# A change to a kernel

A Trainium2 kernel in Tile. Each change is traced through the code before it is run; then its result is given, and at the end why.

## The inputs

From the reference program:

~~~python
D_MODEL = 1024
BATCH = 1
SEQ = 1024
DEPTH = 1
RET_HEADS = 4
RET_DK = 256
RET_DV = 512
RET_CHUNK = 128
RET_QK_W = RET_HEADS * RET_DK
RET_V_W = RET_HEADS * RET_DV
ATT_GROUPS = ((128, 1), (512, 4), (2048, 16))
N_ATT_GROUPS = len(ATT_GROUPS)
ATT_HEADS_PER_GROUP = 4
ATT_HEAD_DIM = 128
ATT_GROUP_W = ATT_HEADS_PER_GROUP * ATT_HEAD_DIM
N_ATT_HEADS = N_ATT_GROUPS * ATT_HEADS_PER_GROUP
REL_BUCKETS = 32
REL_MAX_DIST = 2048
D_FF = 4 * D_MODEL
N_BRANCHES = 2
RMS_EPS = 1e-6
GN_EPS = 1e-5
ROPE_BASE = 10000.0
IN_SIZES = ([RET_QK_W, RET_QK_W, RET_V_W, RET_V_W]
            + [ATT_GROUP_W] * (3 * N_ATT_GROUPS)
            + [D_MODEL] * N_BRANCHES)
IN_COLS = sum(IN_SIZES)
IN_OFFSETS = [sum(IN_SIZES[:i + 1]) for i in range(len(IN_SIZES) - 1)]
kernel_name = "hybrid_retention_dilated_attn_block"
_drawn_inputs = setup_inputs
def setup_inputs(seed: int = 0) -> dict:
    key = jax.random.key(seed)
    ks = jax.random.split(key, 18)
    nrm = jax.random.normal
    f32 = jnp.float32
    return {
        "x": nrm(ks[0], (BATCH, SEQ, D_MODEL), f32),
        "c": nrm(ks[1], (BATCH, D_MODEL), f32),
        "w_ada": nrm(ks[2], (DEPTH, D_MODEL, 6 * D_MODEL), f32) * D_MODEL ** -0.5,
        "b_ada": nrm(ks[3], (DEPTH, 6 * D_MODEL), f32) * 0.02,
        "norm1_g": 1.0 + 0.02 * nrm(ks[4], (DEPTH, D_MODEL), f32),
        "w_in": nrm(ks[5], (DEPTH, D_MODEL, IN_COLS), f32) * D_MODEL ** -0.5,
        "rel_bias": nrm(ks[6], (REL_BUCKETS, N_ATT_HEADS), f32) * 0.5,
        "ret_gn_g": 1.0 + 0.02 * nrm(ks[7], (DEPTH, RET_V_W), f32),
        "ret_gn_b": 0.02 * nrm(ks[8], (DEPTH, RET_V_W), f32),
        "w_ret_out": nrm(ks[9], (DEPTH, RET_V_W, D_MODEL), f32) * RET_V_W ** -0.5,
        "w_att_out": nrm(ks[10], (DEPTH, ATT_GROUP_W, D_MODEL), f32) * ATT_GROUP_W ** -0.5,
        "w_o": nrm(ks[11], (DEPTH, D_MODEL, D_MODEL), f32) * D_MODEL ** -0.5,
        "norm2_g": 1.0 + 0.02 * nrm(ks[12], (DEPTH, D_MODEL), f32),
        "w_ff1": nrm(ks[13], (DEPTH, D_MODEL, D_FF), f32) * D_MODEL ** -0.5,
        "w_ff2": nrm(ks[14], (DEPTH, D_FF, D_MODEL), f32) * D_FF ** -0.5,
        "norm_f_g": 1.0 + 0.02 * nrm(ks[15], (D_MODEL,), f32),
    }
def setup_inputs(seed=0):
    import zlib
    import numpy as np
    out = dict(_drawn_inputs(seed))
    spreads = {}
    factors = {'norm1_g': 5.291,
     'ret_gn_g': 21.418,
     'ret_gn_b': 21.525,
     'norm2_g': 13.749,
     'norm_f_g': 21.063,
     'rel_bias': 14.762}
    for name, (base, spread) in spreads.items():
        noise = np.random.default_rng([zlib.crc32(name.encode()), seed]).standard_normal(out[name].shape)
        drawn = base * np.exp(spread * noise) if base else spread * noise
        out[name] = __import__('jax').numpy.asarray(drawn.astype(out[name].dtype))
    for name, factor in factors.items():
        out[name] = (out[name] * factor).astype(out[name].dtype)
    return out
~~~

## The kernel

This version passes the check below. Parts that the changes do not touch are left out, as marked.

~~~python
import itertools
import math
from contextlib import ExitStack
import numpy as np
import concourse.bass as bass
import concourse.tile as tile
from concourse import mybir
from concourse._compat import with_exitstack
F32 = mybir.dt.float32
F32R = mybir.dt.float32r
AF = mybir.ActivationFunctionType
ALU = mybir.AluOpType
AX = mybir.AxisListType
P = 128
# ... lines 15 to 21 left out
DFF = 4096
# ... lines 23 to 44 left out
class Steps:
# ... lines 46 to 49 left out
    def mark(self):
        self.marks.append(sum(len(loads) for loads, _, _ in self.steps))
    def add(self, body, loads=(), manual=False):
        self.steps.append((list(loads), body, manual))
    def run(self, pre):
# ... lines 55 to 70 left out
        def prepare(s, room, only=False):
# ... lines 72 to 74 left out
            while len(results[s]) < len(loads):
                prep = loads[len(results[s])][1]
                if getattr(prep, "weight", False):
# ... lines 78 to 84 left out
                results[s].append(prep(raws.pop(state["used"])))
# ... lines 86 to 99 left out
        for s, (loads, body, manual) in enumerate(self.steps):
# ... lines 101 to 103 left out
            if manual == "late":
# ... lines 105 to 111 left out
def block_kernel(ctx, tc, io, stop=None, dbg=None):
# ... lines 113 to 130 left out
    def ps_mm(name):
        return PS["p"].tile([P, 2, 512], F32, tag="mm", bufs=2, name=name)
# ... lines 133 to 149 left out
    def split_w(raw):
        hi = whl.tile([P, 1024], F32R, tag="wh", name=raw.name + "h")
        lo = whl.tile([P, 1024], F32R, tag="wl", name=raw.name + "l")
        nc.scalar.copy(hi, raw)
# ... lines 154 to 161 left out
            nc.tensor.matmul(o, wh, xl, start=False, stop=False, skip_group_check=skip)
        for o, (xh, xl) in zip(outs, xs):
            nc.tensor.matmul(o, wh, xh, start=False, stop=last, skip_group_check=skip)
    def wk(w, k):
        return w[0][:, k * P:(k + 1) * P], w[1][:, k * P:(k + 1) * P]
    ORDER = ("11", "s1", "s3", "s2", "12", "22", "s4")
    OPERAND = {"11": "11", "12": "21", "s1": "t1", "s2": "t2", "s3": "t3", "22": "t4", "s4": "22"}
    BANK = {"11": 0, "12": 0, "s1": 1, "s4": 1, "s2": 2, "s3": 3, "22": 3}
    class Blocks:
        def __init__(self, name, operands, slots, kept, place, sums, temps, out):
            self.name, self.x, self.slots, self.kept = name, operands, slots, kept
            self.place, self.sums, self.temps, self.out = place, sums, temps, out
            self.raw, self.w, self.ps, self.t, self.s = {}, {}, {}, {}, {}
            self.low = None
        def prep(self, *items):
            for q, n in items:
                b11, b12 = self.raw[q, 1][:, :512], self.raw[q, 1][:, 512:]
                b21, b22 = self.raw[q, 2][:, :512], self.raw[q, 2][:, 512:]
                if self.low and self.low[:2] == (q, {"s2": "s1", "s4": "s2"}.get(n)):
                    self.flush()
                if n[0] == "s":
                    if n == "s1":
                        self.s[q] = self.sums(f"{self.name}s{q}")
                    src = self.s[q][:, int(n == "s3")]
                    x, y = {"s1": (b21, b22), "s2": (src, b11), "s3": (b21, b11), "s4": (src, b12)}[n]
                    nc.vector.tensor_add(src, x, y)
                else:
                    src = {"11": b11, "12": b12, "22": b22}[n]
                kind = self.slots.pop(0)
                t = self.place(kind, f"{self.name}w{q}{n}")
                nc.scalar.copy(t[:, :512], src)
                self.flush()
                self.low = q, n, t, src
                self.w[q, n] = t, kind
        def flush(self):
            if self.low:
                _, _, t, src = self.low
                self.low = None
                nc.vector.tensor_sub(t[:, 512:], src, fv(t[:, :512]))
        def mm(self, q, n, ms=range(4)):
            if self.low and self.low[:2] == (q, n):
                self.flush()
            bank = BANK[n]
            ps = self.ps.setdefault(q, [None] * 4)
            if ps[bank] is None:
                ps[bank] = ps_s(f"{self.name}p{q}{bank}")
            t, kind = self.w[q, n]
            for m in ms:
                mm3([ps[bank]], (t[:, m * P:m * P + P], t[:, 512 + m * P:512 + m * P + P]), [self.x[OPERAND[n], m]],
                    m == 0 and n not in ("12", "s4", "22"), m == 3, True)
            if ms[-1] == 3 and self.kept(kind):
                self.slots.append(kind)
# ... lines 214 to 223 stand in the diff
                self.out(q, "22", v, d)
            elif n == "12":
                self.out(q, "11", a)
            elif n == "22":
                self.out(q, "21", c, u)
            elif n == "s4":
                self.out(q, "12", u, d)
        def run(self, items, sums, before=lambda q, n: None, after=lambda q, n: None, ahead=(), rate=lambda q: 9):
            items_ahead = lambda i: i + 1 < len(items) and items[i + 1][1] in ahead
            for i, (q, n) in enumerate(items):
                before(q, n)
                self.mm(q, n)
                if n in ahead:
                    self.post(q, n)
                for _ in range(min(rate(q), len(sums))):
                    if len(self.slots) < 2:
                        break
                    self.prep(sums.pop(0))
                if not items_ahead(i):
                    self.flush()
                if n not in ahead:
                    self.post(q, n)
                after(q, n)
    r0 = ExitStack()
    right0 = r0.enter_context(tc.tile_pool(name="right0", bufs=1, side="right"))
    cb = right0.tile([P, 1024], F32, name="cb")
    hpool_ctx = ExitStack()
    hpool = hpool_ctx.enter_context(tc.tile_pool(name="hpool", bufs=1))
    hh = [hpool.tile([P, S], F32R, name=f"hh{k}") for k in range(NK)]
    hl = [hpool.tile([P, S], F32R, name=f"hl{k}") for k in range(NK)]
    def halves(h, l):
        return [(h[:, :512], l[:, :512]), (h[:, 512:], l[:, 512:])]
    hx = [halves(hh[k], hl[k]) for k in range(NK)]
    decay = right0.tile([P, H * C], F32, name="decay")
    cs = right0.tile([P, 2, S], F32, name="cossin")
    x_ctx = ExitStack()
    xpool = x_ctx.enter_context(tc.tile_pool(name="xpool", bufs=1, reuse_waits="tile"))
    def x4(name, dt=F32):
        return xpool.tile([P, 1024], dt, tag="x", bufs=26, name=name)
    xt = [x4(f"xt{k}") for k in range(NK)]
    rb1 = x4("rb1")
    onehot = [x4("onehot0"), x4("onehot1")]
    rows = [x4("rows"), onehot[1][:, 384:]]
    brow_d = [dram.tile([12, 384], F32, name=f"browd{g}") for g in range(3)]
    bias_d = [[dram.tile([P, 384], F32, name=f"biasd{g}_{a}") for a in range(4)] for g in range(3)]
    early = {}
    def early_load(k):
        for i in (SC1 + k, SH1 + k):
            early[i] = x4(f"em{i}")
            nc.sync.dma_start(early[i], io["w_ada"][i])
        nc.sync.dma_start(xt[k], io["xT"][k])
# ... lines 275 to 342 left out
    def bias_rows(g):
        ps = ps_s(f"pb{g}")[:12, :384]
        nc.tensor.matmul(ps, rel[:33], bias_cut(onehot, g)[:33], start=True, stop=True)
        r = bias_cut(rows, g)[:12]
        nc.scalar.copy(r, ps)
# ... lines 348 to 357 left out
    def mod_prep(i):
        def prep(raw):
            nc.vector.scalar_tensor_tensor(raw, raw, 1.0, cb, op0=ALU.mult, op1=ALU.mult,
                                           accum_out=mods[:, i:i + 1])
            nc.vector.tensor_add(mods[:, i:i + 1], mods[:, i:i + 1], vec[:, VC_BADA + i:VC_BADA + i + 1])
        return prep
# ... lines 364 to 379 left out
    def proj_mm(ps, w, ks=range(NK)):
# ... lines 381 to 413 left out
    WN = ("11", "12", "22", "s1", "s2", "s3", "s4")
    wv_d = {n: [dram.tile([P, 1024], F32, name=f"wrv{n}{j}") for j in range(4)] for n in WN}
    ws_d = {n: [dram.tile([P, 1024], F32, name=f"wro{n}{j}") for j in range(4)] for n in WN}
    WB = {"s1": 2, "s3": 2, "11": 0, "12": 1, "22": 3}
    copies = [(d, src, n, j) for d, src in ((wv_d, "w_rv"), (ws_d, "w_ret_out"))
              for ns in (("s1", "s3"), ("11",), ("12",), ("22",)) for j in range(4) for n in ns]
    def copy_block():
        if copies:
            d, src, n, j = copies.pop(0)
            nc.sync.dma_start(d[n][j], io[src][WB[n], j])
            if n == "s3":
                quarter_sums(d, io[src], j)
    def quarter_sums(d, src, j):
        s1, s2, s3, s4 = (d[f"s{i}"][j] for i in (1, 2, 3, 4))
        def add(out, x):
            nc.gpsimd.dma_start(out, x, accum_op=ALU.add, max_dma_last_dim=8192)
        add(s1, src[3, j])
        add(s3, src[0, j])
        nc.gpsimd.dma_start(s2, s1)
        add(s2, src[0, j])
        nc.gpsimd.dma_start(s4, s2)
# ... lines 435 to 478 left out
    def jit_qk(i):
# ... lines 480 to 487 left out
        nc.scalar.copy(t[:, 0], src)
# ... lines 489 to 498 left out
    def s_kt(i):
# ... lines 500 to 503 left out
        ps = ps_s(f"sT{h}{c}")
# ... lines 505 to 519 left out
        nc.scalar.copy(sm, ps[:, :C])
        nc.vector.tensor_add(sm, sm, ps[:, C:2 * C])
        nc.vector.tensor_mul(sm, sm, decay[:, h * C:(h + 1) * C])
        nc.scalar.copy(smh, sm)
# ... lines 524 to 535 left out
    def on_T(h, c):
        po = ps_s(f"oT{h}{c}", (P, 4, P))
        on = hd["o", h, c]
        if c == 0:
            hd["on", h] = [etile(f"on{h}{e}") for e in range(4)]
        for e in range(4):
            nc.tensor.transpose(po[:, e, :], on[:, e * P:(e + 1) * P], ident)
        for e in range(4):
            nc.scalar.copy(hd["on", h][e][:, c * C:(c + 1) * C], po[:, e, :])
# ... lines 545 to 555 left out
    def chunk(h, c, ahead, w=None):
# ... lines 557 to 571 left out
        if c < NC - 1:
            kh, kl = hd["k", g]
            for i in range(2):
                kv = ps_s(f"kv{h}{c}{i}")
                mm3([kv], (kh[:, i, :], kl[:, i, :]), [(vh, vl)], True, True)
                kvs.append(kv)
# ... lines 578 to 580 left out
        for i, kv in enumerate(kvs):
            if g == 0:
                nc.scalar.copy(sh[:, i, :], kv)
# ... lines 584 to 600 left out
        for i in range(2) if g == 0 else ():
            nc.scalar.copy(st[:, i, :], kvs[i])
        if g > 0 and c < NC - 1:
            for i in range(2):
                nc.scalar.copy(sh[:, i, :], st[:, i, :])
# ... lines 606 to 619 left out
        on = p.tile([P, DV], F32, tag="on", bufs=1, name=f"onm{h}{c}")
# ... lines 621 to 633 left out
    def av_k(g, k, w):
# ... lines 635 to 648 left out
        for c in range(NC) if k == NK - 1 else ():
# ... lines 650 to 652 left out
            nc.scalar.copy(o, av[g][c])
            nc.sync.dma_start(va_d[g][c * C:(c + 1) * C], o)
    def split_first(raw):
        hi = whl.tile([P, 1024], F32R, tag="wh", name=raw.name + "h")
        lo = whl.tile([P, 1024], F32R, tag="wl", name=raw.name + "l")
        nc.scalar.copy(hi, raw)
        first["lows"].append(lambda: nc.vector.tensor_sub(lo, raw, fv(hi)))
        return hi, lo
    split_first.weight = True
    def av_first(kk):
        def body(ahead, w):
            for k in (2 * kk, 2 * kk + 1):
                if k == 0:
                    for j, rb in enumerate(first["rb"]):
                        nc.scalar.copy(rb1[:, 512 * j:512 * j + 512], rb)
# ... lines 668 to 702 left out
    def sums_of_h(name, ms=range(4)):
        low = None
        for m in ms:
# ... lines 706 to 718 left out
            else:
                r = o0
                nc.vector.scalar_tensor_tensor(r, o0, sh, o1, op0=ALU.add, op1=ALU.subtract)
            if name != "t4":
                t = x4(f"xa{name}{m}", F32R)
                XA[name, m] = t[:, :512], t[:, 512:]
            if low:
                nc.vector.tensor_sub(low[0], low[1], fv(low[2]))
            hi, lo = XA[name, m]
            nc.scalar.copy(hi, r)
            low = lo, r, hi
        nc.vector.tensor_sub(low[0], low[1], fv(low[2]))
    def av_step(g, kk):
        def body(w):
            if (g, kk) == (1, 0):
                for m in range(4):
                    nc.sync.dma_start(h12_d[m][:, 0], fv(hh[2 * m][:, 512:]))
                    nc.sync.dma_start(h12_d[m][:, 1], fv(hl[2 * m][:, 512:]))
                sh = mods[:, SH1:SH1 + NK].rearrange("p (m j) -> p m j", j=2)
                nc.vector.tensor_sub(dsh1, sh[:, :, 0], sh[:, :, 1])
            for k in (2 * kk, 2 * kk + 1):
                av_k(g, k, w)
            if g == 1 and kk < 3:
                sums_of_h(("t1", "t3", "t2")[kk])
            if (g, kk) == (1, 3):
                a_load(0, 1)
                a_load(0, 2)
            if (g, kk) == (2, 1):
                BA.prep((0, "11"), (0, "s1"))
            if (g, kk) == (2, 2):
                a_load(1, 1)
                a_load(1, 2)
                BA.prep((0, "s3"), (0, "s2"))
        return body
    r_pairs = [("r", t, h) for h in range(H) for t in "qk"]
    a_pairs = [("a", g, p) for p in range(2) for g in range(3)]
    g_pairs = [("g", i) for i in range(len(GATES) // 2)]
    PAIRS = [{"r": r_pairs, "a": a_pairs, "g": g_pairs}[i].pop(0) for i in "rargrargrargrargaa"]
    NA = len(PAIRS)
    OA = {}
    def a_load(q, part):
        pair = PAIRS[q]
        src = io[{"g": "w_gate2", "a": "w_aq"}.get(pair[0]) or f"w_r{pair[1]}"]
        i = 2 * pair[1] + pair[2] if pair[0] == "a" else pair[-1]
        if q == 0 or q % 2 == 0 and part == 2:
            r = x4(f"wa{q}{part}")
        else:
            r = wraw.tile([P, 1024], F32, tag="raw", name=f"wa{q}{part}")
        nc.sync.dma_start(r, src[2 * i + part - 1])
        BA.raw[q, part] = r
    def a_place(kind, name):
        return x4(name, F32R) if kind == "x" else whl.tile([P, 1024], F32R, tag=kind, name=name)
# ... lines 771 to 779 stand in the diff
            OA[q] = [x4(f"qa{q}{i}") for i in range(2)]
        i, t = int(n[0]) - 1, int(n[1]) - 1
        o, view = OA[q][i][:, 512 * t:512 * t + 512], lambda z: z
        if pair[0] == "a" and pair[1] == 1:
            o = OA[q][i].rearrange("p (r n i) -> p r n i", r=4, n=2)[:, :, t, :]
            view = lambda z: z.rearrange("p (i r) -> p r i", r=4)
        elif pair[0] == "a" and pair[1] == 2:
            o = OA[q][i].rearrange("p (r i) -> p r i", r=8)[:, :, 64 * t:64 * t + 64]
            view = lambda z: z.rearrange("p (i r) -> p r i", r=8)
        f = AF.Sigmoid if pair[0] == "g" else AF.Copy
        if y is None:
            nc.scalar.activation(o, view(x), f)
        else:
            (nc.vector.tensor_add if n == "12" else nc.vector.tensor_sub)(o, view(x), view(y))
            if pair[0] == "g":
                nc.scalar.activation(o, o, f)
        if n in ("12", "21"):
            if pair[0] == "g":
                dst = gate_d[GATES[2 * pair[1] + i]]
            elif pair[0] == "a":
                dst = aq_d[pair[2], pair[1], i]
            else:
                return
            nc.sync.dma_start(dst, OA[q][i])
    def rotate(q):
        _, t, h = PAIRS[q]
        u, v = BA.t[q]
        for hf in range(2):
            hs = slice(512 * hf, 512 * hf + 512)
            x1, x2, cos, sin = OA[q][0][:, hs], OA[q][1][:, hs], cs[:, 0, hs], cs[:, 1, hs]
            for f, o, x, y in ((nc.vector.tensor_mul, u, x2, sin), (nc.vector.tensor_mul, v, x1, sin),
                               (nc.vector.tensor_mul, x1, x1, cos), (nc.vector.tensor_mul, x2, x2, cos),
                               (nc.vector.tensor_sub, x1, x1, u), (nc.vector.tensor_add, x2, x2, v)):
                f(o, x, y)
                yield
        for i in range(2):
            nc.sync.dma_start(qk_d[h][:, 2 * (t == "k") + i], OA[q][i])
    gate_d = [dram.tile([P, S], F32, name=f"gated{i}") for i in range(16)]
    BA = Blocks("qa", XA, ["x"] * 4 + ["wh", "wl"] * 3, lambda kind: True, a_place, a_two, a_temps, a_out)
    def queries_keys(ahead):
        for _ in range(4):
            copy_block()
        sums = [(q, n) for q in range(NA) for n in ORDER][4:]
        def before(q, n):
            if n == ORDER[0] and q + 2 < NA:
                for part in (1, 2):
                    a_load(q + 2, part)
        turns = []
        def after(q, n):
            if q == 0 and n in ("11", "s1"):
                sums_of_h("t4", (0, 1) if n == "11" else (2, 3))
            if q == 0 and n == "22":
                gn_signs()
            if n in ("s1", "s2", "12"):
# ... lines 834 to 836 left out
            if n == ORDER[-1] and PAIRS[q][0] == "r":
                while turns:
                    drain(turns.pop())
                turns.append(rotate(q))
            if q == NA - 1 and n in ("s1", "s4"):
# ... lines 842 to 845 left out
        BA.run([(q, n) for q in range(NA) for n in ORDER], sums, before, after, ("s2",), lambda q: 1 if q == 0 else 2)
# ... lines 847 to 849 left out
    VPLAN = {"11": ("11", 1, "a"), "12": ("21", 1, "b"), "s1": ("t1", 1, "c"), "s2": ("t2", -1, "a"),
             "s3": ("t3", -1, "a"), "22": ("t4", -1, "a"), "s4": ("22", 1, "c")}
    VSEQ = [(hp, n) for hp in range(2) for n in VPLAN]
    V = {"post": []}
# ... lines 854 to 872 left out
    def v_mm(i, p):
        hp, n = VSEQ[i]
        x, _, bank = VPLAN[n]
        new = n in ("11", "12", "s1")
# ... lines 877 to 882 left out
    def v_post(i, p):
        hp, n = VSEQ[i]
        ps = V["ps", VPLAN[n][2], p]
# ... lines 886 to 888 left out
        if n in ("11", "s2"):
            nc.scalar.copy(r1, ps)
            return
        if n == "s1":
# ... lines 893 to 902 left out
        else:
            src, dst = {"12": (r1, r1), "s3": (r2, r2), "s4": (r1, r2)}[n]
            (nc.vector.tensor_sub if n == "s3" else nc.vector.tensor_add)(dst, src, ps)
            nc.scalar.copy(t[:, 0], dst)
            nc.vector.tensor_sub(t[:, 1], dst, fv(t[:, 0]))
        blk = {"12": "11", "s4": "12", "s3": "22", "22": "21"}[n]
        nc.sync.dma_start(v_d[2 * hp + int(blk[0]) - 1][:, p + 4 * (int(blk[1]) - 1)], fv(t))
    def values(ahead):
        last = len(VSEQ) - 1
        for i, (hp, n) in enumerate(VSEQ):
            if i + 2 <= last:
                v_load(i + 2)
            for p in range(4):
                v_mm(i, p)
                if V["post"]:
                    v_post(*V["post"].pop())
                V["post"].append((i, p))
# ... lines 920 to 937 left out
        v_post(*V["post"].pop())
# ... lines 939 to 1023 left out
    def q_prep(pair, g, a):
        def prep(raw):
            hi, lo = ring(f"qh{pair}{g}{a}"), ring(f"ql{pair}{g}{a}")
            nc.scalar.mul(hi, raw, QSCALE)
            nc.vector.scalar_tensor_tensor(lo, raw, QSCALE, fv(hi), op0=ALU.mult, op1=ALU.subtract)
            A["q", g, a] = (hi, lo)
        return prep
    def k_split(pair, g, a, ps):
        hi, lo = ring(f"kh{pair}{g}{a}"), ring(f"kl{pair}{g}{a}")
        src, h_, l_ = by_blocks(ps, g), shaped(hi, g), shaped(lo, g)
        nc.scalar.copy(h_, src)
        nc.vector.tensor_sub(l_, src, fv(h_))
        A["k", g, a] = (hi, lo)
    def scores_gen(pair, g, a):
# ... lines 1038 to 1041 left out
        for bank in SB[g]:
# ... lines 1043 to 1045 left out
            for blk in bank:
# ... lines 1047 to 1049 left out
                cols.append((col, n))
# ... lines 1051 to 1102 left out
    def v_split(pair, g, low=True):
        for j in range(2):
            lo = A["l", g, j]
            hi = v_tile(pair, g, j, "vh")
            nc.scalar.copy(hi, fv(lo))
# ... lines 1108 to 1172 left out
    PT = {
# ... lines 1174 to 1178 left out
    def pv_tr(pair, g, a, bank):
# ... lines 1180 to 1186 left out
        nc.scalar.copy(ph[:, :n], pt[:, :n])
        nc.vector.tensor_sub(pl[:, :n], pt[:, :n], fv(ph[:, :n]))
        return ph, pl
    def pv_mm(g, a, bank, pt, acc, seen):
        ph, pl = pt
        runs = []
        for i, (q, half, k) in enumerate(bank):
            if runs and runs[-1][2] == k and q == runs[-1][1] + runs[-1][3] and q % 4 != 0:
                runs[-1][3] += 1
            else:
                runs.append([i, q, k, 1])
# ... lines 1198 to 1207 left out
    def pv_end(pair, g, a, acc):
        f = flat(acc)
        sumt = A["P", 0, a][:, :1024]
        if g == 0:
            nc.scalar.copy(sumt, f)
        else:
            t = A["P", g, a][:, :1024]
            nc.scalar.copy(t, f)
# ... lines 1216 to 1218 left out
        if g == 2:
# ... lines 1220 to 1222 left out
            nc.scalar.copy(ah, sumt)
            nc.vector.tensor_sub(al, sumt, fv(ah))
            A["att", h] = (ah, al)
    def pv(pair, *groups):
        items = [(g, a, bank) for g in groups for a in range(2) for bank in PT[g]]
        accs = {}
        queue = []
        def mm(g, a, bank, pt):
            if (g, a) not in accs:
                accs[g, a] = (ps_mm(f"pv{pair}{g}{a}"), set())
            pv_mm(g, a, bank, pt, *accs[g, a])
            if bank is PT[g][-1]:
                pv_end(pair, g, a, accs[g, a][0])
                return True
            return False
        for item in items:
            if item[2] is PT[item[0]][0]:
                del A["scaled", item[0], item[1]]
            queue.append((*item, pv_tr(pair, *item)))
            yield item is items[2]
            if len(queue) == 3:
                yield mm(*queue.pop(0))
        for item in queue:
            yield mm(*item)
# ... lines 1247 to 1290 left out
    def cover_step(pair, n):
        i = COVER[pair][n]
        def body(*args):
# ... lines 1294 to 1319 left out
            if n < 3:
                nc.vector.tensor_copy(t[:, :512], ps[:, 0])
                nc.scalar.copy(t[:, 512:], ps[:, 1])
                raw_gates.append((i, t))
# ... lines 1324 to 1333 left out
    for pair in range(2):
        for i, (g, a) in enumerate(combos):
            steps.add(att_step(pair, i),
                      [wsplit(io["w_ak"][g * 4 + 2 * pair + a])] +
                      ([(aq_d[pair, *combos[i - 1]], q_prep(pair, *combos[i - 1]))] if i > 0 else []),
                      manual=("late" if pair else True) if i == 0 else False)
        for n in range(len(COVER[pair])):
            more = [(aq_d[pair, *combos[-1]], q_prep(pair, *combos[-1]))] if n == 0 else []
            steps.add(cover_step(pair, n), more + [wsplit(io["w_gate"][len(COVER[0]) * pair + n])], manual={2: True, 3: "late"}.get(n, False))
    G = {}
    gate_ctx = ExitStack()
    mh_ctx = ExitStack()
    def gate_step(ahead, w):
        while sums_left:
            result_sum()
        ps = ps_mm("gate9")
# ... lines 1350 to 1353 left out
        G["p"] = gate_ctx.enter_context(tc.tile_pool(name="gates", bufs=1, side="right", reuse_waits="tile"))
        t = G["p"].tile([P, S], F32, tag="g1", bufs=8, name="g11")
        nc.scalar.activation(t, flat(ps), AF.Sigmoid)
        G[1, 1] = t
# ... lines 1358 to 1361 left out
        G[b, j] = G["p"].tile([P, S], F32, tag=f"g{b}", bufs=8, name=f"g{b}{j}")
        nc.sync.dma_start(G[b, j], gate_d[8 * b + j])
    steps.add(gate_step, [wsplit(io["w_gate"][len(COVER[0] + COVER[1])])], manual="late")
    def open_mh():
        hpool_ctx.close()
        G["mh"] = mh_ctx.enter_context(tc.tile_pool(name="mh", bufs=1, reuse_waits="tile"))
        nc.vector.scalar_tensor_tensor(a2, mods[:, SC2:SC2 + NK], 1.0, vec[:, VC_N2:VC_N2 + NK],
                                       op0=ALU.add, op1=ALU.mult)
        G["mp"] = mh_ctx.enter_context(tc.tile_pool(name="mp", bufs=1, reuse_waits="tile"))
# ... lines 1371 to 1374 left out
    def k4_mm(ps, w, f, xs, ks=range(4)):
# ... lines 1376 to 1401 left out
    RPLAN = {"11": ("11", -1, "a"), "s1": ("t1", 1, "c"), "s2": ("t2", 1, "a"), "s4": ("22", 1, "c"),
             "s3": ("t3", -1, "a"), "12": ("21", 1, "b"), "22": ("t4", -1, "a")}
    RSEQ = [(n, c) for n in RPLAN for c in range(2)]
    Q = {"ps": {}, "post": [], "last": [], "todo": []}
# ... lines 1406 to 1419 left out
    def r_low(*now):
        Q["last"].append(now)
# ... lines 1422 to 1447 left out
    def r_w(i, s):
        lo, hi = Q["w", i, s], r_place(i, "h", s)
        nc.scalar.copy(hi, fv(lo))
        r_low(lo, hi, 1.0)
        Q["w", i, s] = hi, lo
    def r_mm(i, p):
        n, c = RSEQ[i]
        bank = RPLAN[n][2]
        new = n in ("11", "s1", "12") and c == 0
# ... lines 1457 to 1462 left out
    def r_post(n, p):
        ps = Q["ps", RPLAN[n][2], p]
        if n == "11":
            Q["r", 2 * p] = G["p"].tile([P, S], F32, tag="g0", bufs=8, name=f"ret{2 * p}")
        if n == "s1":
# ... lines 1468 to 1471 left out
        dst = {"11": e[:, :512], "12": e[:, :512], "s2": e[:, 512:], "s4": e[:, 512:]}.get(n)
        if n[0] == "s" and n in ("s1", "s3"):
            dst = o[:, 512:]
        if n in ("11", "s1", "s2"):
            nc.scalar.copy(dst, ps)
        else:
            (nc.vector.tensor_add if n == "12" else nc.vector.tensor_sub)(dst, dst, ps)
    def r_gate_load(blk):
        for j in range(2):
            t = G["mp"].tile([P, 2, 512], F32, tag="rl", bufs=2, name=f"ga{blk}{j}")
# ... lines 1482 to 1490 left out
            nc.vector.scalar_tensor_tensor(ga, Q["ps", "a", p], -1.0, ga, op0=ALU.mult, op1=ALU.mult)
# ... lines 1492 to 1496 left out
    def r_split(blk, p):
# ... lines 1498 to 1504 left out
        nc.scalar.copy(hi, m)
        nc.vector.tensor_sub(lo, m, fv(hi))
        G["m", i, hf] = hi, lo
    DONE = {"s4": "12", "s3": "22", "12": "11"}
    def ret_out(ahead):
        banks(True)
        for p in range(4):
            Q["ps", "c", p] = ps_s(f"roc{p}")
        for i, (n, c) in enumerate(RSEQ):
            if i + 2 < len(RSEQ):
                r_w_load(i + 2)
            if i + 3 < len(RSEQ):
                r_x_load(i + 3)
            blk = {6: "12", 9: "22", 11: "11", 13: "21"}.get(i)
            if blk:
                r_gate_load(blk)
            for p in range(4):
                r_mm(i, p)
                if Q["post"]:
                    r_post(*Q["post"].pop())
                if c == 1:
                    Q["post"].append((n, p))
                if p < 2 and i + 1 < len(RSEQ):
                    r_w(i + 1, p)
                elif p > 1 and i + 2 < len(RSEQ):
                    r_x(i + 2, p - 2)
                if p == 3 or i >= len(RSEQ) - 2:
                    r_flush()
                if c == 0 and i > 0 and RSEQ[i - 1][0] in DONE:
                    r_final(DONE[RSEQ[i - 1][0]], p)
                if i == len(RSEQ) - 1:
                    if p < 2:
                        r_split("11", 2 * p)
                        r_split("11", 2 * p + 1)
                    if p > 0:
                        r_final("21", p - 1)
                    if p == 1:
                        ahead(1)
            if i == len(RSEQ) - 2:
                for f in (1, 3, 5, 7):
                    x1_load(f)
        for f in (0, 2, 4, 6):
            x1_load(f)
        r_final("21", 3)
    for j in range(4):
        steps.add(att_out_step(j), [wsplit(io["w_att_out"][j])])
    steps.add(ret_out, manual=True)
    def x1_load(f, src=None):
        t = G["p"].tile([P, S], F32, tag="g0", bufs=8, name=f"x1{'r' if src else ''}_{f}")
        nc.sync.dma_start(t, (src or io["xT"])[f])
        G["x1", f] = t
    def norm_acc(x, f, key, pool):
        n = x.shape[1]
        if f == 0:
            acc = pool.tile([P, 512], F32, tag="nacc", bufs=2, name=f"acc{key}")[:, :n]
# ... lines 1560 to 1566 stand in the diff
        def body(w):
            if hf == 0 and f < 4:
                r_split("12", f)
                r_split("22", f)
            if hf == 0 and 0 < f < 5:
                w1_load((f - 1) % 2, 1 + (f - 1) // 2)
            if (hf, f) in EARLY:
                BF.prep(*EARLY[hf, f])
            if hf == 1 and f in (5, 6):
                w1_load(2, f - 4)
            hs = slice(512 * hf, 512 * hf + 512)
            ps = ps_s(f"wo{hf}{f}")
            ks = (0, 2, 4, 6, 1, 3, 5, 7)
            for k in ks:
                mm3([ps], wk(w, k), [G["m", k, hf]], k == 0, k == 7)
            if hf == 1 and f == 0:
                G["rs"] = rstd_rows(G["acc", "n20"], "n20", G["mp"])
            if hf == 1 and f == 1:
                G["rb"] = rstd_bcast(G["rs"], 0, 4, "n20")
            if hf == 1 and 1 < f < 7:
                h2_first(((0, 1), (2,), (3, 4), (5,), (6, 7))[f - 2])
            x = G["x1", f][:, hs]
            nc.vector.scalar_tensor_tensor(x, ps, mods[:, G1 + f:G1 + f + 1], x, op0=ALU.mult, op1=ALU.add)
            nc.sync.dma_start(x1_d[f][:, hs], x)
            norm_acc(x, f, f"n2{hf}", G["mp"])
        return body
    x1_d = [dram.tile([P, S], F32, name=f"x1d{f}") for f in range(8)]
    X = {}
    EARLY = {(0, 4): ((0, "11"), (1, "11")), (0, 5): ((0, "12"), (1, "12")), (0, 6): ((0, "s1"), (0, "s3")),
             (0, 7): ((1, "s1"), (1, "s3")), (1, 0): ((0, "s2"), (0, "s4")), (1, 1): ((1, "s2"), (1, "s4")),
             (1, 6): ((0, "22"),), (1, 7): ((1, "22"),)}
    def h2_first(ks):
        def low():
            k, t, lo, hi = G.pop("h2low")
            nc.vector.scalar_tensor_tensor(lo, t, mods[:, SH2 + k:SH2 + k + 1], fv(hi), op0=ALU.add, op1=ALU.subtract)
        for k in ks:
            t = G["x1", k][:, :512]
            nc.vector.scalar_tensor_tensor(t, t, a2[:, k:k + 1], G["rb"], op0=ALU.mult, op1=ALU.mult)
            hi, lo = mh(f"h2h{k}"), mh(f"h2l{k}")
            nc.scalar.activation(hi, t, AF.Identity, bias=mods[:, SH2 + k:SH2 + k + 1])
            X[("11", "21")[k % 2], k // 2] = (hi, lo)
            if "h2low" in G:
                low()
            G["h2low"] = (k, t, lo, hi)
        if ks[-1] == NK - 1:
            low()
    for hf in range(2):
        for f in range(8):
            steps.add(wo_step(hf, f), [wsplit(io["w_o"][f])])
    steps.mark()
    M = {}
    NQ = DFF // 256
    NS = 3
    a_d = {t: dram.tile([P, S], F32, name=f"ad{t}") for t in range(8 * NS, 2 * NQ)}
    xs_d = [dram.tile([P, 7, 4, 512], F32, name=f"xsd{c}") for c in range(NS)]
    def w1_load(q, part):
        if q < 2:
            t = G["p"].tile([P, 1024], F32, tag="g1", bufs=8, name=f"w1r{q}{part}")
        elif q < 3:
            t = wraw.tile([P, 1024], F32, tag="raw", name=f"w1r{q}{part}")
        else:
            t = G["p"].tile([P, 1024], F32, tag="g0", bufs=8, name=f"w1r{q}{part}")
        nc.sync.dma_start(t, io["w_ff1"][2 * q + part - 1])
        BF.raw[q, part] = t
    def f_place(kind, name):
        if kind[:3] == "att":
            return A["r1"].tile([P, 1024], F32R, tag="att", bufs=8, name=name)
        if kind == "g1":
            return G["p"].tile([P, 1024], F32R, tag="g1", bufs=8, name=name)
# ... lines 1636 to 1643 stand in the diff
        i, t = int(n[0]) - 1, int(n[1]) - 1
        o = M["out", q][i][:, 512 * t:512 * t + 512]
        if y is None:
            nc.scalar.activation(o, x, AF.Relu)
        else:
            (nc.vector.tensor_add if n == "12" else nc.vector.tensor_sub)(o, x, y)
            nc.scalar.activation(o, o, AF.Relu)
        nc.scalar.activation(o, o, AF.Square)
        if n in ("12", "21"):
            r = M["out", q][i]
            if q >= 4 * NS:
                nc.sync.dma_start(a_d[2 * q + i], r)
            elif i == 0:
                nc.sync.dma_start(xs_d[q // 4][:, 0, q % 4], r[:, :512])
            else:
                nc.sync.dma_start(xs_d[q // 4][:, 1:3, q % 4], r.rearrange("p (t x) -> p t x", t=2))
    def a_sums(q, part):
        e, o = M["out", q]
        r = A["r1"].tile([P, 2, 512], F32, tag="att", bufs=8, name=f"as{q}{part}")
        if part == 0:
            nc.vector.tensor_sub(r[:, 0], e[:, :512], e[:, 512:])
            nc.vector.scalar_tensor_tensor(r[:, 1], r[:, 0], -1.0, o[:, 512:], op0=ALU.mult, op1=ALU.subtract)
            M["t2", q] = r[:, 1]
        else:
            nc.vector.tensor_sub(r[:, 0], o[:, 512:], e[:, 512:])
            nc.vector.scalar_tensor_tensor(r[:, 1], M.pop(("t2", q)), -1.0, o[:, :512], op0=ALU.mult,
                                           op1=ALU.subtract)
        nc.sync.dma_start(xs_d[q // 4][:, 3 + 2 * part:5 + 2 * part, q % 4], r)
    BF = Blocks("f", X, ["g1"] * 4 + ["att*"] * 4 + ["att"] * 2 + ["att*"] * 2 + ["wh", "wl"] * 3,
                lambda kind: kind in ("att", "wh", "wl"), f_place, f_sums, f_temps, f_out)
    def x_split(name, m, src, pool, tag, bufs, k=None):
        if tag == "mh":
            hi, lo = mh(f"x{name}{m}h"), mh(f"x{name}{m}l")
        else:
            t = pool.tile([P, 1024], F32R, tag=tag, bufs=bufs, name=f"x{name}{m}")
            hi, lo = t[:, :512], t[:, 512:]
        X[name, m] = hi, lo
        if k is None:
            nc.scalar.copy(hi, src)
            return lambda: nc.vector.tensor_sub(lo, src, fv(hi))
        sh = mods[:, SH2 + k:SH2 + k + 1]
        nc.scalar.activation(hi, src, AF.Identity, bias=sh)
        return lambda: nc.vector.scalar_tensor_tensor(lo, src, sh, fv(hi), op0=ALU.add, op1=ALU.subtract)
    def ff1(ahead):
        def t_(k, half):
            return G["x1", k][:, 512 * half:512 * half + 512]
        def norm(k):
            t = t_(k, 1)
            nc.vector.scalar_tensor_tensor(t, t, a2[:, k:k + 1], G["rb"], op0=ALU.mult, op1=ALU.mult)
        BF.mm(0, "11", range(3))
        G["rs"] = rstd_rows(G["acc", "n21"], "n21", G["mp"], lambda: BF.prep((2, "11"), (2, "s1")))
        BF.mm(0, "11", range(3, 4))
        BF.post(0, "11")
        BF.mm(1, "11", range(2))
# ... lines 1698 to 1705 stand in the diff
            norm(2 * m)
            t1 = t_(2 * m, 0)
            nc.vector.tensor_sub(t1, t1, t_(2 * m, 1))
            if low:
                low()
# ... lines 1711 to 1718 stand in the diff
                norm(2 * m + 1)
            lows.append(x_split("22", m, t_(2 * m + 1, 1), None, "mh", 32, 2 * m + 1))
            t3 = t_(2 * m, 1)
            nc.vector.scalar_tensor_tensor(t3, t3, dsh[:, m:m + 1], t_(2 * m + 1, 1), op0=ALU.add, op1=ALU.subtract)
            if m > 0:
                low()
            low = x_split("t3", m, t3, G["p"], "g1", 8)
        def t2(m):
            k = 2 * m + 1
            t = t_(k, 1)
            lows[m]()
            nc.vector.scalar_tensor_tensor(t, t, mods[:, SH2 + k:SH2 + k + 1], t_(2 * m, 0), op0=ALU.add, op1=ALU.add)
            return x_split("t2", m, t, G["p"], "g1", 8)
        for m in range(4):
            l = t2(m)
            low()
            low = l
            if m == 0:
                BF.mm(0, "s3")
                BF.mm(1, "s3")
        low()
        BF.mm(0, "s2")
        BF.mm(1, "s2")
        def t4(m):
            k = 2 * m + 1
            t = t_(k, 0)
            nc.vector.scalar_tensor_tensor(t, t, mods[:, SH2 + k:SH2 + k + 1], t_(k, 1), op0=ALU.add, op1=ALU.subtract)
            return x_split("t4", m, t, A["r1"], "att", 8)
        low = t4(0)
        BF.post(0, "s2")
        low()
        low = t4(1)
        BF.post(1, "s2")
        low()
        low = t4(2)
        l = t4(3)
        low()
        l()
        for k in range(NK):
            del G["x1", k]
# ... lines 1759 to 1767 stand in the diff
                for part in (1, 2):
                    w1_load(q + 2, part)
# ... lines 1770 to 1776 stand in the diff
                a_sums(*late[q, n])
            if q == NQ - 2 and n in ("12", "22"):
# ... lines 1779 to 1785 stand in the diff
        b_x(1, 1)
    PLAN = {"11": (0, "a", "11", 1), "s1": (3, "c", "22", -1), "s2": (4, "a", "12", 1), "s4": (2, "c", "12", 1),
            "s3": (5, "a", "22", -1), "12": (1, "b", "11", 1), "22": (6, "a", "21", -1)}
    SEQ = [(c, n) for c in range(NS) for n in PLAN]
    RAWS = [dict(zip(("11", "21", "22", "12"), t)) for t in
            (("raw raw", "raw rl", "rl wh", "wl wh"), ("wl wl", "wh raw", "raw raw", "rl rl"),
             ("wh wh", "wl wl", "wl wh", "rl rl"))]
    B = {"low": [], "ps": {}, "post": []}
    def b_tiles(name):
        return (G["p"].tile([P, S], F32R, tag="g1", bufs=8, name=name + "h"),
                A["r1"].tile([P, S], F32R, tag="att", bufs=8, name=name + "l"))
    def b_raw(c, b, s):
        tag = RAWS[c][b].split()[s]
        pool = {"raw": wraw, "rl": G["mp"]}.get(tag, whl)
        t = pool.tile([P, 1024], F32, tag=tag, bufs=2 if tag == "rl" else 3, name=f"w2r{c}{b}{s}")
        nc.sync.dma_start(t, io["w_ff2s"][(4 * c + ("11", "12", "21", "22").index(b)) * 2 + s])
        B[c, b, s] = t
    def b_flush():
        if B["low"]:
            lo, src, hi = B["low"].pop()
            nc.vector.tensor_sub(lo, src, fv(hi))
    def b_split(hi, lo, src):
        nc.scalar.copy(hi, src)
        b_flush()
        B["low"].append((lo, src, hi))
    def b_load(i):
        for j in range(2):
            if i < len(SEQ):
                c, n = SEQ[i]
                src = xs_d[c][:, PLAN[n][0], 2 * j:2 * j + 2].rearrange("p m x -> p (m x)")
            else:
                src = a_d[8 * NS + 2 * (i - len(SEQ)) + j]
            lo = A["r1"].tile([P, S], F32R, tag="att", bufs=8, name=f"b{i}{j}l")
            nc.sync.dma_start(fv(lo), src)
            B["x", i, j] = lo
    def b_x(i, j):
        lo = B["x", i, j]
        hi = G["p"].tile([P, S], F32R, tag="g1", bufs=8, name=f"b{i}{j}h")
        b_split(hi, lo, fv(lo))
        if i < len(SEQ):
            B["x", i, j] = [(hi[:, 512 * m:512 * m + 512], lo[:, 512 * m:512 * m + 512]) for m in range(2)]
        else:
            M["a", 8 * NS + 2 * (i - len(SEQ)) + j] = hi, lo
    def b_w(i, p):
        c, n = SEQ[i]
        b11, b12, b21, b22 = (B[c, b, p // 2][:, 512 * (p % 2):512 * (p % 2) + 512] if (c, b, p // 2) in B else None
                              for b in ("11", "12", "21", "22"))
        if n == "s1":
            B["s", p] = G["mh"].tile([P, 512], F32, tag="mh", bufs=32, name=f"w2s{c}{p}")
        if n == "s3":
            src = b21
            nc.vector.tensor_add(src, b21, b11)
        elif n[0] == "s":
            src = B["s", p]
            nc.vector.tensor_add(src, *{"s1": (b21, b22), "s2": (src, b11), "s4": (src, b12)}[n])
# ... lines 1841 to 1845 left out
    def b_mm(i, p):
        c, n = SEQ[i]
        bank = PLAN[n][1]
        if n in ("11", "s1", "12"):
            B["ps", bank, p] = ps_s(f"f2{bank}{i}{p}")
        ps, (wh, wl) = B["ps", bank, p], B["w", i, p]
        for m in range(4):
            mm3([ps], (wh[:, m * P:m * P + P], wl[:, m * P:m * P + P]), [B["x", i, m // 2][m % 2]],
                m == 0 and n in ("11", "s1", "12"), m == 3, True)
# ... lines 1855 to 1859 left out
        nc.vector.scalar_tensor_tensor(x, B["ps", bank, p], g, x, op0=ALU.mult, op1=ALU.add)
    def second_ahead(n):
# ... lines 1862 to 1865 left out
        elif n == "s1":
# ... lines 1867 to 1870 left out
        elif n == "s3":
# ... lines 1872 to 1879 left out
    def ff2_blocks(ahead):
        for i, (c, n) in enumerate(SEQ):
# ... lines 1882 to 1887 left out
            if c + 1 < NS:
                for b in {"s3": ("11", "21"), "12": ("12",), "22": ("22",)}.get(n, ()):
# ... lines 1890 to 1893 left out
            for p in range(4):
# ... lines 1895 to 1899 left out
                if B["post"]:
                    b_post(*B["post"].pop())
                B["post"].append((i, p))
# ... lines 1903 to 1906 left out
        b_post(*B["post"].pop())
    def a_prep(t):
        def prep(raw):
            hi, lo = b_tiles(f"a{t}")
            nc.scalar.copy(hi, raw)
            nc.vector.tensor_sub(lo, raw, fv(hi))
            M["a", t] = (hi, lo)
        return prep
# ... lines 1915 to 1927 left out
    def last_prep(j):
        def prep(raw):
            for f in range(2):
                src = raw[:, 512 * f:512 * f + 512]
                hi, lo = mh(f"wlh{j}{f}"), mh(f"wll{j}{f}")
                nc.scalar.copy(hi, src)
                nc.vector.tensor_sub(lo, src, fv(hi))
                WL[2 * j + f] = (hi, lo)
        return prep
    def ff2_last(r, j):
        t0, n = RUNS[r]
        hs = slice(t0, t0 + n)
        def body():
            for i in (2 * j, 2 * j + 1):
# ... lines 1942 to 1947 left out
                norm_acc(x, i, f"nf{r}", G["mp"])
# ... lines 1949 to 1965 left out
    def fin_rows(r):
        G["rs", r] = rstd_rows(G["acc", f"nf{r}"], f"nf{r}", G["mp"])
# ... lines 1968 to 1980 left out
    def staging(r, i):
        n = RUNS[r][1]
        if n == 512:
            t = G["mp"].tile([P, 1024], F32, tag="rl", bufs=2, name=f"out{r}{i}")
# ... lines 1985 to 1999 left out
    steps.run(startup)
# ... lines 2001 to 2070 left out
    gates = lambda js: np.concatenate([w[:, 10752 + P * j:10752 + P * j + P] for j in js], axis=1)
# ... lines 2072 to 2098 left out
def kernel(**inputs):
# ... lines 2100 to 2104 left out
    for name, a in packed.items():
# ... lines 2106 to 2113 left out
~~~

## The check

Each version is built for the chip and then run in the instruction-level simulator with its race detector on. The run must end, and the outputs must be finite and agree with the reference within bounds. A version can fail by a data race, a semaphore race, a deadlock, NaN or inf, wrong values, a read of memory that it has not written, or a refusal by the build. The simulator fills memory that was never written with NaN and refuses most reads of bytes that still belong to an earlier tile. Tile gives a tile its slot at its first write; tiles of one tag take their slots in the order in which the code first writes them, while other ready work may be reordered; a deadlock over slots is found when the kernel is built.

## Change 1, to the kernel above

~~~diff
--- before.py
+++ after.py
@@ -214,10 +214,12 @@
         def post(self, q, n):
             a, d, b, c = self.ps[q]
             if n == "11":
-                self.t[q] = self.temps(f"{self.name}t{q}")
+                self.t[q] = [self.temps(f"{self.name}t{q}", 0)]
                 nc.scalar.copy(self.t[q][0], a)
                 return
-            u, v = self.t[q]
+            if n == "s2":
+                self.t[q].append(self.temps(f"{self.name}t{q}", 1))
+            u, v = self.t[q][0], self.t[q][-1]
             if n == "s2":
                 nc.vector.tensor_sub(u, u, b)
                 nc.vector.tensor_sub(v, c, u)
@@ -771,9 +773,11 @@
     def a_two(name):
         t = x4(name)
         return t.rearrange("p (a b) -> p a b", a=2)
-    def a_temps(name):
-        t = a_two(name)
-        return t[:, 0], t[:, 1]
+    pairs = {}
+    def a_temps(name, i):
+        if i == 0:
+            pairs[name] = a_two(name)
+        return pairs[name][:, i]
     def a_out(q, n, x, y=None):
         pair = PAIRS[q]
         if q not in OA:
@@ -1560,7 +1564,7 @@
             nc.scalar.activation(acc, x, AF.Square)
             G["acc", key] = acc
         else:
-            sq = pool.tile([P, 512], F32, tag="nsq", bufs=2, name=f"sq{key}{f}")[:, :n]
+            sq = pool.tile([P, 512], F32, tag="nsq", bufs=3, name=f"sq{key}{f}")[:, :n]
             nc.scalar.activation(sq, x, AF.Square)
             (nc.vector if f == 7 else nc.gpsimd).tensor_add(G["acc", key], G["acc", key], sq)
     def wo_step(hf, f):
@@ -1636,8 +1640,9 @@
         return whl.tile([P, 1024], F32R, tag=kind, name=name)
     def f_sums(name):
         return G["mp"].tile([P, 2, 512], F32, tag="rl", bufs=2, name=name)
-    def f_temps(name):
-        return [G["mp"].tile([P, 512], F32, tag=t, bufs=2, name=name + t) for t in ("nsq", "h2t")]
+    def f_temps(name, i):
+        t = ("nsq", "h2t")[i]
+        return G["mp"].tile([P, 512], F32, tag=t, bufs=3 - i, name=name + t)
     def f_out(q, n, x, y=None):
         if ("out", q) not in M:
             M["out", q] = [G["p"].tile([P, S], F32, tag="g0", bufs=8, name=f"a{2 * q + i}") for i in range(2)]
@@ -1698,8 +1703,11 @@
         G["rb"] = rstd_bcast(G["rs"], 0, 4, "n21")
         BF.mm(1, "11", range(2, 4))
         BF.post(1, "11")
-        BF.prep((2, "s3"))
+        BF.prep((2, "s3"), (2, "12"))
         BF.mm(0, "12")
+        t = G["mp"].tile([P, 512], F32, tag="f11", name="f11")
+        nc.scalar.copy(t, BF.ps[0][0])
+        BF.ps[0][0] = t
         BF.mm(1, "12")
         low = None
         for m in range(4):
@@ -1711,8 +1719,11 @@
             low = x_split("t1", m, t1, None, "mh", 32)
         norm(1)
         low()
+        BF.mm(2, "11")
+        BF.post(2, "11")
         BF.mm(0, "s1")
         BF.mm(1, "s1")
+        BF.mm(2, "12")
         lows = []
         for m in range(4):
             if m > 0:
@@ -1759,9 +1770,9 @@
         for q in (3, 4):
             for part in (1, 2):
                 w1_load(q, part)
-        for q in range(2):
+        for q in range(3):
             BF.post(q, "12")
-        sums = [(q, n) for q in range(2, NQ) for n in ORDER]
+        sums = [(q, n) for q in range(2, NQ) for n in ORDER if (q, n) not in ((2, "11"), (2, "12"))]
         items = [(q, n) for n in ("s4", "22") for q in range(2)] + sums
         def before(q, n):
             if q > 2 and n == ORDER[0] and q + 2 < NQ:
@@ -1770,7 +1781,7 @@
             if q == NQ - 1 and n in ("s2", "12"):
                 for f in range(3):
                     x1_load(f + 3 * (n == "12"), x1_d)
-        late = {(0, "22"): (0, 0), (2, "11"): (0, 1), (2, "12"): (1, 0), (2, "22"): (1, 1)}
+        late = {(0, "22"): (0, 0), (2, "s1"): (0, 1), (2, "s2"): (1, 0), (2, "22"): (1, 1)}
         late.update({(q + 1, n): (q, part) for q in range(2, 4 * NS) for part, n in enumerate(("11", "s1"))})
         def after(q, n):
             if (q, n) in late:
@@ -1779,7 +1790,7 @@
                 b_raw(0, "11", int(n == "22"))
             if q == NQ - 1:
                 second_ahead(n)
-        BF.run(items, sums[3:], before, after, ("s2",))
+        BF.run(items, sums[2:], before, after, ("s2",))
         x1_load(6, x1_d)
         x1_load(7, x1_d)
         b_x(1, 0)
~~~

### Trace

1. The hunks, in order.
 - `Blocks.post`: `self.t[q]` becomes a list. Temporary 0 is made at "11" and temporary 1 is appended at "s2".
 - `a_temps(name, i)`: one x4 tile is kept in `pairs`, with half `i` returned.
 - `norm_acc`: tag "nsq" goes from 2 to 3 slots, [P,512] F32 each.
 - `f_temps(name, i)`: "nsq" with 3 slots for i=0, "h2t" with 2 for i=1.
 - `ff1`: (2,"12") is prepared early. A new tile "f11" takes PSUM bank 0 of q=0. The products (2,"11") and (2,"12") move forward.
 - `BF.post(q, "12")` now also runs for q=2; `sums` loses two items; `late` gets new keys; the run receives `sums[2:]`.

2. Temporaries in `post`. With `u, v = self.t[q][0], self.t[q][-1]`, is `v` ever used while it equals `u`? `v` is used in the "s2" branch only, after the append. The "12", "22" and "s4" branches read `a`, `c`, `u`, `d`. For post(2,"12") the list has one element, so `v` is `u` and goes unread. `rotate` does `u, v = BA.t[q]` after "s4", when the list has two. The a-side halves `[:, 0]` and `[:, 1]` are those of the earlier code.

3. PSUM banks in `ff1`. `BANK` gives 11,12→0; s1,s4→1; s2→2; s3,22→3. The earlier version held 0.0, 1.0, 0.1, 1.1, 0.3, 1.3, 0.2, 1.2 together, eight banks. The new version adds 2.0, written at `BF.mm(2, "11")` before the s1 banks. Does that make nine? `nc.scalar.copy(t, BF.ps[0][0])` follows `BF.mm(0, "12")`, the last product for bank 0 of q=0, and `BF.ps[0][0] = t` drops the later PSUM read. So 0.0 is freed and 2.0 replaces it: eight again. The copy does not wait for anything that 2.0 blocks.

4. Is the value in "f11" complete? Post(0,"11") copied the 11 product to `u` before `BF.mm(0, "12")` accumulated, so `u` holds the plain 11 product. The f11 copy comes after all four m of "12". Post(0,"12") then runs `activation(o, x, AF.Relu)` from SBUF. ScalarE reads both memories, so the operand is legal. No later `mm` touches bank index 0 of q=0, so the tile is never a matmul target. Bank 2.0 opens with start=True at "11", m=0, clearing the bits of its own bank only; "12" accumulates there after the post(2,"11") copy.

5. Weights of q=2. `slots` has 4+4+2+2+6 = 18 entries. EARLY takes 12 (four g1, eight att kinds) plus wh and wl for the two "22" items, making 14. (2,"11") takes wh, (2,"s1") wl, (2,"s3") wh, (2,"12") wl: exactly 18, so `pop(0)` does not run dry. Each of wh and wl has three tiles live, matching the 3 in `b_raw`'s tile call; the w_o weights before them are read by earlier matmuls.

6. Low half of (2,"12"). After the prep, `self.low` is (2,"12") and unwritten. Is it read too soon? `mm(0,"12")`, `mm(1,"12")`, `mm(2,"11")` and the s1 products do not use it. `mm(2,"12")` meets `self.low[:2] == (q, n)` and flushes. The low of "11" was flushed in prep of "s1", that of "s1" in prep of "s3", that of "s3" in prep of "12". `raw[2,1]` was loaded at step (1,5), and q=3 and q=4 load under "g0", so the source bytes stay.

7. Slots after that. (2,"11") returns wh, (2,"12") wl, (0,"s2") att. In the run, (0,"s4") adds att: four. The loop preps (2,"s2")→wh, (2,"22")→wl, (2,"s4")→att, then stops at one. This agrees with `sums[2:]`, since the filtered list begins s1, s3, s2, 22, s4 and the first two are prepared. The "s2" low is flushed in the prep of "22", before "s4" overwrites the sum.

8. Operands. X["11",m] and X["21",m] come from `h2_first` in earlier steps. Both moved products use those only, and the q=0 and q=1 products already read the same tiles.

9. Tag "g0", 8 slots, looks the most dangerous. Post "s2" of q=0 and q=1 first writes `out[1]` for each (2 slots, after `t2` is done with the even x1 tiles). Then w1 of 3 and 4 take 4, and out0[0], out1[0] take 2: eight. Post(2,"12") now wants out2[0], a ninth. Can it block its own release? out0 is released after its DMA stores and `a_sums(0, 1)`. Those need the (0,"s4") and (0,"22") products, their own banks 0.1 and 0.3, `u0`, and an "att" slot. None needs out2[0] or bank 2.0. The next first writes in "g0" are out2[1] and w1 of q=5, which out0 does not wait for either. Other ready work may pass the blocked activation, so it is written late without a cycle.

10. What the late write holds is bank 2.0. During (2,"s1"), (2,"s3"), (2,"s2") the most is q0 and q1 with two banks each, 2.0, and three new ones: eight. The two b banks were freed by post "s2", and 1.0 by post(1,"12"). `a_sums(0, 1)` has no data dependence on the q=2 products in any case.

11. Tag "att", 8 slots. t4 holds four; (2,"s4") and (3,"11") (prepared after (0,"22") returns wh) hold two; as00 and as01 take the remaining two. As10 waits only for the DMA of as00. No cycle.

12. Tag "nsq". u0, u1, u2 are live together, hence three slots; the n21 squares are finished because `rstd_rows` follows them. u3 is first written at (3,"11"), after u0's last use in the (0,"s4") and (0,"22") posts. "h2t": v0 and v1 each end in their own post "s2", so two serve.

13. `late`. Items of q=2 no longer include "11" and "12"; the new keys are "s1", "s2", "22". They give a_sums (0,1), (1,0), (1,1) in that order, after (0,0) at (0,"22"). `M["t2", q]` is set before each pop, and all of out0 and out1 is written by then.

14. Space. Pool "mp" grows by 2048 bytes for nsq and 2048 for f11. The total cannot be formed, since several pools are left out. The definition of `ps_s` and any other users of "nsq" are also unseen.

15. Weighing: no printed line gives a race, stale read, wrong operand or slot cycle. The riskiest new access is the first write of out2[0] with "g0" full, closed by `late` placing `a_sums(0, 1)` on data independent of it. Residual risk is space for the 4 KiB. The forecast is that it passes.

Verdict before the run: it passes the check (chance of passing: 76 in 100).

### Result

The version deadlocked.

~~~text
DeadlockException: Deadlock detected!
Tile a4_13348 (needed by I-13350, InstActivation from kernel.py::1652) is waiting for a slot of tag 'g0' of pool 'gates' (bufs=8); all of that tag's slots are held by a0_13310, a1_13311, a2_13322, a3_13323, w1r31_13336, w1r32_13338, w1r41_13340, w1r42_13342.
If the tiles on a line above must be live at the same time, raise bufs= for their tag or give some of them another tag.
  line 2120, in kernel: with tile.TileContext(nc) as tc:
~~~

## Trying a fix

The message says that `a4`, tile 0 of q=2, needs a ninth "g0" slot for its first Relu. The holders are `a0` to `a3`, both outputs of q=0 and q=1, and the four `w1r3` and `w1r4` loads. Step 9 counted this but took the wait as harmless. `for q in range(3)` sets it off: `BF.post(2, "12")` is issued before the "s4" and "22" posts and before every `a_sums`. Those later lines finish `a0` and `a1`, and they include ScalarE work behind the blocked Relu. Likely that Relu keeps them back; the printed lines show no other cycle. A repair must issue the Relu after `a_sums(0, 1)`, the last reader of `a0` and `a1`. A ninth "g0" slot would cost 4 KiB more; moving the post costs none and keeps the early products.

~~~diff
--- before.py
+++ after.py
@@ -1771,5 +1771,5 @@
             for part in (1, 2):
                 w1_load(q, part)
-        for q in range(3):
+        for q in range(2):
             BF.post(q, "12")
         sums = [(q, n) for q in range(2, NQ) for n in ORDER if (q, n) not in ((2, "11"), (2, "12"))]
@@ -1787,4 +1787,6 @@
             if (q, n) in late:
                 a_sums(*late[q, n])
+            if (q, n) == (2, "s1"):
+                BF.post(2, "12")
             if q == NQ - 2 and n in ("12", "22"):
                 b_raw(0, "11", int(n == "22"))
~~~

At (2,"s1") all posts of q=0 and q=1 and `a_sums(0, 1)` are issued, so `a4` and then `a5` can take the slots of `a0` and `a1`. The `w1r5` loads follow `a_sums(1, 1)`, which frees `a2` and `a3`. PSUM bank 2.0 stays held longer, but the q=0 and q=1 banks are finished, so at most four banks are needed. The 4 KiB added to "mp" and the left-out lines are the remaining risk. A pass is likely. Chance of passing: 82 in 100.

The patched version passed the check.

The run confirms that issuing `BF.post(2, "12")` after `a_sums(0, 1)` removes the deadlock, and that the 4 KiB added to "mp" fits; the patched version was not run on a chip. It does not show that the blocked Relu was what kept ScalarE work back. The patch cures the fault for the check. It gives up the early read of bank 2.0, while both moved products stay early. No hunk was tested alone. The count of four banks before the run holds only from (2,"s1") on: while the "s4" and "22" products run, bank 2.0 is held together with two banks each of q=0 and q=1, five of the eight. Nor must a repair move the Relu behind `a_sums(0, 1)`: a ninth "g0" slot, the other way named there, was not tried.

## Why change 1 failed

The deciding rule comes from the message and `bufs=8`: with all slots of a tag held at a first write, that write waits for a held tile's last use, and here no held tile's last use stood earlier in code order. Before the change, post(2,"12") ran inside `BF.run`, after `late` had placed `a_sums(0, 1)` at (2,"11"). That order protected the line.

On a chip. The build stops while the instructions are being ordered, so no program exists and nothing reaches a chip.

The trace in hindsight. Step 9 went wrong. It counted right, "a ninth", and named the right tile, then closed with "Other ready work may pass the blocked activation, so it is written late without a cycle." It took for granted that the freeing work would be placed ahead; it checked products, banks and slots, but not the engine that the blocked write shares with that work. That this engine closes the cycle stays likely, not shown.

Step 15 repeated the mistake by resting the pass on `late`. The patched version keeps `late` as it is and moves only the post behind it.

Step 11 is also loose. The slot of `as00` waits for more than its DMA, because `a_sums(0, 1)` reads it through `M.pop(("t2", q))`. That makes no cycle.

To carry over. When a line that first writes a tile is moved ahead, count the live tiles of its tag at that write. If the tag is full, see whether the last use of some held tile stands earlier in code order; where none does, the build rests on the scheduler pulling that use forward, which fails where that use is held back behind the blocked write.
